# A change to a kernel

A Trainium2 kernel in Tile. Each change is traced through the code before it is run; then its result is given, and at the end why.

## The reference

~~~python
import math
import jax, jax.numpy as jnp
from jax import lax
import numpy as np
D_MODEL = 1024
BATCH = 1
SEQ = 2048
DEPTH = 1
GLA_HEADS = 4
GLA_DK = 64
GLA_DV = 128
GLA_QK_WIDTH = GLA_HEADS * GLA_DK
GLA_WIDTH = GLA_HEADS * GLA_DV
GATE_RANK = 16
GATE_NORMALIZER = 16.0
CHUNK = 64
CONV_WIDTH = D_MODEL // 2
CONV_GROUPS = 8
CONV_K = 3
MIX_WIDTH = GLA_WIDTH + CONV_WIDTH
D_FF = int(math.ceil(8 * D_MODEL / 3 / 256) * 256)
NORM_EPS = 1e-6
COL_Q = GLA_QK_WIDTH
COL_K = GLA_QK_WIDTH
COL_V = GLA_WIDTH
COL_G = GLA_WIDTH
COL_A = GATE_RANK
COL_CB = CONV_WIDTH
COL_CC = CONV_WIDTH
COL_CH = CONV_WIDTH
IN_COLS = COL_Q + COL_K + COL_V + COL_G + COL_A + COL_CB + COL_CC + COL_CH
kernel_name = "hymba_gla_shortconv_block"
def rmsnorm(x, g):
    xf = x.astype(jnp.float32)
    y = xf * lax.rsqrt(jnp.mean(xf * xf, axis=-1, keepdims=True) + NORM_EPS)
    return (y * g.astype(jnp.float32)).astype(x.dtype)
def gla_chunked(q, k, v, log_a):
    bsz, seq, heads, dk = q.shape
    dv = v.shape[-1]
    n_chunks = seq // CHUNK
    def to_chunks(t):
        return t.astype(jnp.float32).reshape(bsz, n_chunks, CHUNK, heads, t.shape[-1]).transpose(1, 0, 3, 2, 4)
    q, k, v, log_a = to_chunks(q), to_chunks(k), to_chunks(v), to_chunks(log_a)
    b = jnp.cumsum(log_a, axis=-2)
    b_last = b[..., -1:, :]
    q_i = q * jnp.exp(b)
    k_i = k * jnp.exp(-b)
    k_s = k * jnp.exp(b_last - b)
    causal = jnp.tril(jnp.ones((CHUNK, CHUNK), dtype=bool))
    scores = jnp.einsum('nbhck,nbhsk->nbhcs', q_i, k_i)
    scores = jnp.where(causal, scores, 0.0)
    o_intra = jnp.einsum('nbhcs,nbhsv->nbhcv', scores, v)
    chunk_kv = jnp.einsum('nbhsk,nbhsv->nbhkv', k_s, v)
    chunk_decay = jnp.exp(b_last[..., 0, :])
    def step(state, inp):
        dec, kv_c = inp
        return dec[..., None] * state + kv_c, state
    state0 = jnp.zeros((bsz, heads, dk, dv), jnp.float32)
    _, state_prev = lax.scan(step, state0, (chunk_decay, chunk_kv))
    o_inter = jnp.einsum('nbhck,nbhkv->nbhcv', q_i, state_prev)
    o = o_intra + o_inter
    return o.transpose(1, 0, 3, 2, 4).reshape(bsz, seq, heads, dv)
def causal_depthwise_conv(u, w):
    seq = u.shape[1]
    u_pad = jnp.pad(u, ((0, 0), (CONV_K - 1, 0), (0, 0)))
    y = w[0] * u_pad[:, 0:seq]
    for j in range(1, CONV_K):
        y = y + w[j] * u_pad[:, j:j + seq]
    return y
def setup_inputs(seed: int = 0) -> dict:
    key = jax.random.key(seed)
    ks = jax.random.split(key, 16)
    f32 = jnp.float32
    n = lambda k, shape, scale: (jax.random.normal(k, shape, f32) * scale)
    return {
        "x": n(ks[0], (BATCH, SEQ, D_MODEL), 1.0),
        "norm1_g": 1.0 + n(ks[1], (DEPTH, D_MODEL), 0.02),
        "w_in": n(ks[2], (DEPTH, D_MODEL, IN_COLS), D_MODEL ** -0.5),
        "w_gate_up": n(ks[3], (DEPTH, GATE_RANK, GLA_QK_WIDTH), GATE_RANK ** -0.5),
        "b_gate": n(ks[4], (DEPTH, GLA_QK_WIDTH), 0.01),
        "gla_norm_g": 1.0 + n(ks[5], (DEPTH, GLA_DV), 0.02),
        "conv_w": n(ks[6], (DEPTH, CONV_K, CONV_WIDTH), CONV_K ** -0.5),
        "w_out": n(ks[7], (DEPTH, MIX_WIDTH, D_MODEL), MIX_WIDTH ** -0.5),
        "norm2_g": 1.0 + n(ks[8], (DEPTH, D_MODEL), 0.02),
        "w_ffn_gate": n(ks[9], (DEPTH, D_MODEL, D_FF), D_MODEL ** -0.5),
        "w_ffn_up": n(ks[10], (DEPTH, D_MODEL, D_FF), D_MODEL ** -0.5),
        "w_ffn_down": n(ks[11], (DEPTH, D_FF, D_MODEL), D_FF ** -0.5),
        "norm_f_g": 1.0 + n(ks[12], (D_MODEL,), 0.02),
    }
def reference(x, norm1_g, w_in, w_gate_up, b_gate, gla_norm_g, conv_w, w_out,
              norm2_g, w_ffn_gate, w_ffn_up, w_ffn_down, norm_f_g):
    bsz, seq, _ = x.shape
    splits = np.cumsum([COL_Q, COL_K, COL_V, COL_G, COL_A, COL_CB, COL_CC])
    for l in range(DEPTH):
        h = rmsnorm(x, norm1_g[l])
        proj = h @ w_in[l]
        p_q, p_k, p_v, p_g, p_a, c_b, c_c, c_h = jnp.split(proj, splits, axis=-1)
        q = p_q.reshape(bsz, seq, GLA_HEADS, GLA_DK) * (GLA_DK ** -0.5)
        k = p_k.reshape(bsz, seq, GLA_HEADS, GLA_DK)
        v = p_v.reshape(bsz, seq, GLA_HEADS, GLA_DV)
        gate_logits = (p_a @ w_gate_up[l] + b_gate[l]).astype(jnp.float32)
        log_a = (jax.nn.log_sigmoid(gate_logits) / GATE_NORMALIZER).reshape(bsz, seq, GLA_HEADS, GLA_DK)
        o = gla_chunked(q, k, v, log_a)
        o = rmsnorm(o, gla_norm_g[l]).astype(x.dtype)
        o = o * jax.nn.silu(p_g.reshape(bsz, seq, GLA_HEADS, GLA_DV))
        o_gla = o.reshape(bsz, seq, GLA_WIDTH)
        u = c_c * c_h
        o_conv = c_b * causal_depthwise_conv(u, conv_w[l])
        mixed = jnp.concatenate([o_gla, o_conv], axis=-1) @ w_out[l]
        x = x + mixed
        h2 = rmsnorm(x, norm2_g[l])
        ffn = (jax.nn.silu(h2 @ w_ffn_gate[l]) * (h2 @ w_ffn_up[l])) @ w_ffn_down[l]
        x = x + ffn
    return rmsnorm(x, norm_f_g)
_drawn_inputs = setup_inputs
def setup_inputs(seed=0):
    import zlib
    import numpy as np
    out = dict(_drawn_inputs(seed))
    spreads = {}
    factors = {'b_gate': 8.0, 'gla_norm_g': 6.834, 'norm2_g': 4.98, 'norm_f_g': 2.887}
    for name, (base, spread) in spreads.items():
        noise = np.random.default_rng([zlib.crc32(name.encode()), seed]).standard_normal(out[name].shape)
        drawn = base * np.exp(spread * noise) if base else spread * noise
        out[name] = __import__('jax').numpy.asarray(drawn.astype(out[name].dtype))
    for name, factor in factors.items():
        out[name] = (out[name] * factor).astype(out[name].dtype)
    return out
~~~

## The kernel

This version passes the check below. Parts that the changes do not touch are left out, as marked.

~~~python
from contextlib import ExitStack, contextmanager
from collections import deque
from functools import partial
from itertools import chain
import concourse.bass as bass
import concourse.tile as tile
from concourse import mybir
from concourse._compat import with_exitstack
from concourse.masks import make_identity
F32 = mybir.dt.float32
F32R = mybir.dt.float32r
U32 = mybir.dt.uint32
I32 = mybir.dt.int32
AF = mybir.ActivationFunctionType
ALU = mybir.AluOpType
PSUM = bass.MemoryType.PSUM
DRAM = bass.MemoryType.DRAM
P = 128
D = 1024
SEQ = 2048
PB = 512
NB = SEQ // PB
KD = D // P
PT = PB // P
HEADS = 4
DFF = 2816
NF = DFF // P
# ... lines 28 to 33 stand in the diff
    ("S3", "T3"), ("S4", "B22"), ("A22", "T4"),
]
LATER = ("B21", "T3", "B22", "T4")
WHOLE = ("T3", "B22", "T4")
C_G1, C_G2, C_GF, C_BG, C_GN, C_CW = 0, 8, 16, 24, 26, 27
N_SMALL = 39
@with_exitstack
def tile_hymba_block(ctx, tc, x, xt, win, wa, wgu, wout, wffn, wdown, wdown_first, small, out):
    nc = tc.nc
    act, dve, pool, pe = nc.scalar, nc.vector, nc.gpsimd, nc.tensor
    def pool_of(name, bufs, **kw):
        return ctx.enter_context(tc.tile_pool(name=name, bufs=bufs, **kw))
    const = pool_of("const", 1)
    opp = pool_of("opp", 28)
    rawp = pool_of("rawp", 2)
    wqp = pool_of("wqp", 4)
    tp = pool_of("tp", 9)
    tiny = pool_of("tiny", 2)
    ps = pool_of("ps", 8, space=PSUM)
    dram = pool_of("dram", 1, space=DRAM)
    mixing = ExitStack()
    mixer = mixing.enter_context(tc.tile_pool(name="mixer", bufs=1))
    mtiny = mixing.enter_context(tc.tile_pool(name="mtiny", bufs=2))
    bx = [mixing.enter_context(tc.tile_pool(name="bx", bufs=11)), None]
    ident = const.tile([P, P], F32, name="ident")
    make_identity(nc, ident)
    ones = const.tile([P, P], F32, name="ones")
    dve.memset(ones[:], 1.0)
    mask = mixer.tile([P, 2, P], F32, name="mask")
    dve.memset(mask[:], 1.0)
    pool.affine_select(
        out=mask[:], in_=mask[:], compare_op=ALU.is_ge, fill=0.0, base=0,
        pattern=[[0, 2], [1, P]], channel_multiplier=-1,
    )
    one_t = ones[:, 0:1]
    eps = const.tile([P, 1], F32, name="eps")
    dve.memset(eps[:], EPS)
    sml = const.tile([P, N_SMALL], F32, name="sml")
    nc.sync.dma_start(sml[:], small)
    minus_bg = const.tile([P, 2], F32, name="minus_bg")
    dve.tensor_scalar(minus_bg[:], sml[:, C_BG : C_BG + 2], -1.0, None, ALU.mult)
    wgu_sb = mixer.tile([96, 256], F32R, name="wgu_sb")
    wa_sb = mixer.tile([P, 23 * 32], F32R, name="wa_sb")
    dve.memset(wa_sb[:].bitcast(F32), 0.0)
    scores = mixer.tile([P, HEADS, P], F32, name="scores")
    dve.memset(scores[:], 0.0)
    carry = mixer.tile([P, 2, P], F32, name="carry")
    state = [mixer.tile([P, P], F32, name=f"state{i}") for i in range(2)]
    halo = mixer.tile([P, 4, 2], F32, name="halo")
    dve.memset(halo[:], 0.0)
    def scratch(name, n):
        return [
            [dram.tile([P, PB], F32, name=f"{name}{b}_{i}") for i in range(n)] for b in range(NB)
        ]
    def made_ahead(name, n):
        return dram.tile([P, PB] if n in WHOLE else [P, 2, PB], F32, name=name)
    s_kq, s_d, s_v, s_g = scratch("sk", 4), scratch("sd", 2), scratch("sv", 4), scratch("sg", 4)
    s_x1 = scratch("sx", KD)
    s_mix = [
        [dram.tile([P, PB] if b < 2 else [P, 2, PB], F32, name=f"sm{b}_{k}") for k in range(4)]
        for b in range(NB)
    ]
    s_conv = {n: [made_ahead(f"sc{n}_{k}", n) for k in range(2)] for _, n in PRODUCTS}
    s_gla = [dram.tile([P, HEADS, 2, PB], F32, name=f"sgla{b}") for b in range(NB)]
    s_act = [
        [
            {
                n: made_ahead(f"sa{half}_{m}_{n}", n)
                for n in ("B11", "B12", "B21", "B22", "T1", "T2", "T3", "T4")
            }
            for m in range(NF // 2)
        ]
        for half in range(2)
    ]
    s_h2 = {n: [dram.tile([P, PB], F32, name=f"sf{n}_{k}") for k in range(4)] for n in LATER}
    s_h2p = {
        n: [made_ahead(f"sh{n}_{k}", n) for k in range(4)] for _, n in PRODUCTS
    }
    s_h1 = {
        n: [made_ahead(f"si{n}_{k}", n) for k in range(4)] for _, n in PRODUCTS
# ... lines 114 to 127 left out
    last_out = []
    unit_splits, unsplit, held, last_plus, with_marks = [], [], [], [], []
    all_plus = []
# ... lines 131 to 144 left out
    def split_in_order(src, hi, lo, gain=None):
# ... lines 146 to 149 left out
        if gain is None:
            late.append(lambda: dve.tensor_tensor(lo, src, top, ALU.subtract))
        else:
            late.append(
# ... lines 154 to 166 left out
    def newton(y, v, l, y0):
        dve.tensor_tensor(l, y0, y0, ALU.mult)
        dve.scalar_tensor_tensor(l, l, -0.5, v, ALU.mult, ALU.mult)
        dve.scalar_tensor_tensor(y, l, 1.5, y0, ALU.add, ALU.mult)
# ... lines 171 to 176 left out
    def position_rstd(n, rbs, *sums):
        s, rb = bank("rs"), bank("rb_ps")
        tot, v, l = [s[:, i * PT : (i + 1) * PT] for i in range(3)]
        y = tiny.tile([P, PT], F32, name="py", tag="py")[:]
        for t in range(PT):
            for i, ssq in enumerate(sums):
# ... lines 183 to 186 left out
        dve.tensor_scalar(v, tot, 1.0 / n, EPS, ALU.mult, ALU.add)
# ... lines 188 to 195 left out
        rbs.append(rb)
    def rsqrt_by_exponent(v, l, y):
        li = l.bitcast(I32)
        dve.tensor_scalar(li, v.bitcast(I32), 1, None, ALU.arith_shift_right)
        dve.tensor_scalar(y.bitcast(I32), li, -1, 0x5F3759DF, ALU.mult, ALU.add)
        for _ in range(3):
            dve.tensor_tensor(l, v, y, ALU.mult)
            dve.scalar_tensor_tensor(l, l, -0.5, y, ALU.mult, ALU.mult)
            dve.scalar_tensor_tensor(y, l, 1.5, y, ALU.add, ALU.mult)
    last_rep = []
    def finish_rstd(v, tot, n, rb=None):
# ... lines 207 to 209 left out
        dve.tensor_scalar(v[:], tot[:], 1.0 / n, EPS, ALU.mult, ALU.add)
        newton((v if rb is None else rb)[:], v[:], l[:], y0[:])
    background = []
    pace, ahead, hurry, steady, hasty = [0], [], [], [], []
    def step():
        while background:
            try:
                next(background[0])
                return
            except StopIteration:
                background.pop(0)
# ... lines 221 to 239 left out
    def unhurried():
        hurry.clear()
        steady.append(True)
# ... lines 243 to 246 left out
    def hastened(steps, n):
        hasty.append(True)
        for i, _ in enumerate(steps):
            if i == n:
                hasty.clear()
            yield
    def h1_paced():
        with_marks.append(True)
# ... lines 255 to 257 left out
    def drain_background(until=lambda: False):
        while background and not until():
# ... lines 260 to 266 left out
    def combine(src, g, rb, put):
        order = [kj for k in range(4) for kj in ((k, 0), (k, 1), (k + 4, 1), (k + 4, 0))]
        ahead, made = deque(), deque()
        def fetch():
            if order:
# ... lines 272 to 274 left out
                ahead.append((k, j, h))
        def quad():
            k, j, h = ahead.popleft()
            fetch()
            with behind(last_plus if with_marks else []):
                return scaled(col(g + k), rb[j], h)
        def keep(*args):
            made.append(args)
            if not with_marks:
                put(*made.popleft())
        def kept():
            while made:
                with behind(last_out + last_plus):
                    put(*made.popleft())
        def subtract(y, a, b):
            with behind(last_plus if with_marks else []):
# ... lines 291 to 325 left out
    def weight_quarter(src):
# ... lines 327 to 330 left out
        else:
            h = wqp.tile([P, 2, PB], F32R, name="wq", tag="wq")
            if n == PB // 2:
                halves.append(h[:, :, n:])
# ... lines 335 to 341 left out
    def raw_weights(src):
# ... lines 343 to 345 left out
        raw_loads.append(load(raw, src))
        return raw
    def unit_weights(src, raw=None, between=()):
# ... lines 349 to 366 left out
        mix(s1, a21, a22, ALU.add)
# ... lines 368 to 383 left out
    def weights_in_step(src, w, after):
# ... lines 385 to 388 left out
        with behind([all_plus[-after]]):
            dve.tensor_tensor(s1, a21, a22, ALU.add)
# ... lines 391 to 395 left out
        with behind(last_out + last_plus):
# ... lines 397 to 399 left out
        with behind(last_out + last_plus):
            w["S4"] = weight_quarter(a12)
        yield
        with behind(last_out + last_plus):
            w["A22"] = weight_quarter(a22)
        yield
    def product_step(o, w, op, k, first):
        n = len(op)
        c = slice(k * P, (k + 1) * P)
        wh, wl = w[:, 0, c], w[:, 1, c]
        xh, xl = op[k][:, 0, :], op[k][:, 1, :]
        pe.matmul(o[:], wh, xh, start=first and k == 0, stop=False, skip_group_check=True)
        pe.matmul(o[:], wh, xl, start=False, stop=False, skip_group_check=True)
        return pe.matmul(o[:], wl, xh, start=False, stop=k == n - 1, skip_group_check=True)
    def unit(src, ops, into=None, onto=None, raw=None, between=(), rest=None, after=None):
# ... lines 415 to 433 left out
        def plus(t, o):
            if ordered:
                queued(dve, lambda: dve.tensor_tensor(t[:], o[:], t[:], ALU.add))
            else:
                with behind(held if rest is not None else []):
                    last_plus[:] = [dve.tensor_tensor(t[:], o[:], t[:], ALU.add)]
                    all_plus.extend(last_plus)
# ... lines 441 to 444 left out
        def copied(name, o, at):
            if onto is not None:
                return plus(onto[at], o)
            t = tt(name) if into is None else into[at]
            last_out[:] = [act.activation(t[:], o[:], AF.Copy)]
# ... lines 450 to 482 left out
    def due(n):
        for o in undivided.pop(n, ()):
            with behind(last_out):
# ... lines 486 to 497 left out
    def row_stats(b):
        ssq = mtiny.tile([P, PT, 2], F32, name="ssq", tag="ssq")
        def fetch(t):
            xs = [bt("xn") for _ in range(2)]
            for e, xn in enumerate(xs):
# ... lines 503 to 507 left out
        for t in range(PT):
# ... lines 509 to 511 left out
            with behind(last_out + held):
                for e, xn in enumerate(xs):
                    act.activation(xn[:], xn[:], AF.Square, accum_out=ssq[:, t, e : e + 1])
            yield
        dve.tensor_tensor(ssq[:, :, 0], ssq[:, :, 0], ssq[:, :, 1], ALU.add)
        squares[b] = ssq
    def rows_rstd(ssq, rb):
        v, l, y = [mtiny.tile([P, PT], F32, name=n, tag=n) for n in ("msq", "rl", "ry")]
        dve.tensor_scalar(v[:], ssq, 1.0 / D, EPS, ALU.mult, ALU.add)
# ... lines 521 to 525 left out
        rb.append(bank("rb_ps"))
# ... lines 527 to 530 left out
    def opening():
# ... lines 532 to 547 left out
        for k in range(KD):
# ... lines 549 to 569 left out
        for k in range(KD):
# ... lines 571 to 579 left out
        ordered.append(True)
# ... lines 581 to 606 left out
        def estimate(b):
            v, l, y = [mtiny.tile([P, PT], F32, name=n, tag=n) for n in ("msq", "rl", "ry")]
            s = squares[b]
            if b == 0:
                queued(
                    dve, lambda: dve.tensor_tensor(s[:, :, 0], s[:, :, 0], s[:, :, 1], ALU.add)
                )
            queued(
                dve,
                lambda: dve.tensor_scalar(v[:], s[:, :, 0], 1.0 / D, EPS, ALU.mult, ALU.add),
# ... lines 617 to 620 left out
        def spread(v, l, y):
            for f in (
                lambda: dve.tensor_tensor(l[:], y[:], y[:], ALU.mult),
                lambda: dve.scalar_tensor_tensor(l[:], l[:], -0.5, v[:], ALU.mult, ALU.mult),
                lambda: dve.scalar_tensor_tensor(v[:], l[:], 1.5, y[:], ALU.add, ALU.mult),
# ... lines 626 to 651 left out
        ops = no_operands()
        def final(n, k, y):
            p = opp.tile([P, 2, PB], F32R, name="op", tag="op")
            ops.setdefault(n, []).append(p)
# ... lines 656 to 671 left out
        def column(u, j, r, k):
# ... lines 673 to 676 left out
            return step3(o[u, j, r], w[u, n], k, p, k == 0, k == KD - 1)
# ... lines 678 to 684 left out
        in_psum = [(k, 0) for k in range(4, KD)]
# ... lines 686 to 722 left out
        with behind([done]):
            for k in range(6, KD):
# ... lines 725 to 730 left out
        for k in range(4, KD):
# ... lines 732 to 734 left out
        with behind([mark]):
            for k in range(KD):
# ... lines 737 to 751 left out
        with behind([done]):
            for k in range(2, KD):
# ... lines 754 to 757 left out
        for k in range(KD):
# ... lines 759 to 762 left out
        with behind([mark]):
            for k in range(KD):
# ... lines 765 to 774 left out
        with behind([mark]):
            for r in range(2):
                for k in range(KD):
# ... lines 778 to 801 left out
    def gate_weights():
        raw = bt("wa", (P, KD, 32))
# ... lines 804 to 812 left out
    def h1_ahead():
        def put(n, k, h):
# ... lines 815 to 819 left out
            for e, y in enumerate((hi, lo)):
# ... lines 821 to 827 left out
        ops = no_operands()
# ... lines 829 to 848 left out
        with tc.issue_after(last_hi[0].ins):
            act.activation(wgu_sb[:], factor[0:96, 0:256], AF.Copy)
        dve.tensor_tensor(
            wgu_sb[low, :], factor[low, 0:256], wgu_sb[low, :].bitcast(F32), ALU.subtract
        )
    def gate(half, ops, mark=None):
        a = bank("a_ps")
        names = "B11", "T1", "B21", "B22"
        with behind([mark] if mark else []):
            for n in names:
                for k in range(4):
                    q = {"B11": 3 * k + 1, "T1": 3 * k, "B21": 2 * k + 13, "B22": 2 * k + 12}[n]
                    w = wa_sb[:, 32 * q : 32 * q + P]
                    for e in range(2):
                        pe.matmul(
                            a[:], w, ops[n][k][:, e, :],
                            start=(n, k, e) == ("B11", 0, 0),
                            stop=n == "B22" and k == 3 and e == 1, skip_group_check=True,
                        )
        if mark:
            yield
        stacks = []
        if half == 0:
            second_factor()
        for j in range(2):
            stack = bx[0].tile([96, PB], F32R, name="a_sb", tag="b")
            r, low = [slice(32 * n, 32 * n + 32) for n in (j, 1 - j)]
            with behind(held):
                act.activation(stack[r, :], a[r, :], AF.Copy)
                act.activation(stack[64:96, :], a[r, :], AF.Copy)
                dve.tensor_tensor(stack[low, :], a[r, :], stack[r, :].bitcast(F32), ALU.subtract)
            stacks.append(stack)
        yield
        for j in range(2):
            small = decays[2 * half + j] = [
                mtiny.tile([P, 2, PT], F32, name=n, tag=n, bufs=4) for n in ("em", "dn", "el")
            ]
            for i in range(2):
                z = bank("z")
                pe.matmul(
                    z[:], wgu_sb[:, i * P : (i + 1) * P], stacks[j][:], start=True, stop=True
                )
                forget_gate(2 * half + j, i, z, *small)
                yield
    def forget_gate(b, i, z, em, dn, el):
        bg = col(C_BG + i)
        t1, t2 = bt("g1"), bt("g2")
        act.activation(t1[:], z[:], AF.Abs, bias=bg)
        act.activation(t2[:], z[:], AF.Relu, bias=minus_bg[:, i : i + 1], scale=-1.0)
        act.activation(t1[:], t1[:], AF.Exp, scale=-1.0)
        act.activation(t1[:], t1[:], AF.Ln, bias=one_t)
        dve.scalar_tensor_tensor(t2[:], t2[:], -1.0, t1[:], ALU.mult, ALU.subtract)
        for t in range(PT):
            s = slice(t * P, (t + 1) * P)
            dve.tensor_tensor_scan(t1[:, s], ones[:], t2[:, s], 0.0, ALU.mult, ALU.add)
        bs = t1.rearrange("p (a b) -> p a b", b=P)
        dd = t2.rearrange("p (a b) -> p a b", b=P)
        act.activation(em[:, i, :], bs[:, :, 63], AF.Exp, scale=1.0 / 16.0)
        dve.tensor_tensor(dd, bs, bs[:, :, 63:64].to_broadcast([P, PT, P]), ALU.subtract)
        act.activation(el[:, i, :], dd[:, :, P - 1], AF.Exp, scale=1.0 / 16.0)
        dve.tensor_tensor(dn[:, i, :], em[:, i, :], el[:, i, :], ALU.mult)
        store(s_d[b][i][:], t2[:])
    def pair_out(y, dst):
        hi = tp.tile([P, PB], F32R, name="hi", tag="t")
        split(y[:], hi[:], y[:].bitcast(F32R))
        store(dst[:, 0, :], hi[:].bitcast(F32))
        store(dst[:, 1, :], y[:])
    def in_proj(half, ops, raw=None, between=(), rest=None):
        def units():
            if half == 0:
                yield unit(win[2], ops, raw=raw, between=between, rest=rest)
            for u in range(0 if half else 3, 12):
                yield unit(win[u], ops, after=2 if half and u < 3 else None)
        units = units()
        for dst, i0 in ((s_kq, 0), (s_kq, 2), (s_v, 0), (s_v, 2)):
            if half == 0 and dst is s_kq:
                continue
            for r, j, c, p in next(units):
                store(dst[2 * half + j][i0 + r][:], settled(c, p)[:])
        for i0 in (0, 2):
# ... lines 929 to 935 stand in the diff
            for r in range(2):
                i = i0 + r
                left = halo[:, i, :]
                for j in range(2):
                    s = tp.tile([P, PB + 2], F32, name="u", tag="t")
                    dve.tensor_tensor(s[:, 2:], ch[r, j][:], cc[r, j][:], ALU.mult)
                    act.activation(s[:, 0:2], left, AF.Copy)
                    left = s[:, PB : PB + 2]
                    y = cc[r, j]
                    act.activation(y[:], s[:, 0:PB], AF.Copy, scale=col(C_CW + i))
                    for n in (1, 2):
                        dve.scalar_tensor_tensor(
                            y[:], s[:, n : n + PB], col(C_CW + 4 * n + i), y[:], ALU.mult, ALU.add
                        )
                if half == 0:
                    act.activation(halo[:, i, :], left, AF.Copy)
            for r, j, c, _ in next(units):
                y = cc[r, j]
                dve.tensor_tensor(y[:], c[:], y[:], ALU.mult)
                dst = s_mix[2 * half + j][i0 + r]
                if half:
                    pair_out(y, dst)
                else:
                    store(dst[:], y[:])
    def gla_half(half):
        chunks = [(b, t) for b in (2 * half, 2 * half + 1) for t in range(PT)]
        with tc.issue_after(last_silu[0].ins):
            tables = act.preload_act_table_set("natural_log_exp_and_others")
        fetched = gla_fetch(*chunks[0])
        yield
        with tc.issue_after(tables.ins):
            cur = gla_scaled(*fetched)
        yield
        o = None
        for n, (b, t) in enumerate(chunks):
            s = gla_scores(b, t, *cur)
            yield
            if n + 1 < len(chunks):
                fetched = gla_fetch(*chunks[n + 1])
            if o is not None:
                yield from gla_finish(*chunks[n - 1], *o)
            o = gla_outputs(b, t, *s)
            if n + 1 < len(chunks):
                cur = gla_scaled(*fetched)
            yield
        yield from gla_finish(b, t, *o)
        done.add((b, t))
        yield
    decays = {}
    done = set()
    def gla_fetch(b, t):
        s = slice(t * P, (t + 1) * P)
        kq, e, vt, g = [bt(n, (P, 4, P)) for n in ("kq", "ee", "vt", "gt")]
        for dst, src in ((kq, s_kq[b]), (e[:, 2:4, :], s_d[b]), (vt, s_v[b]), (g, s_g[b])):
            for i, r in enumerate(src):
                load(dst[:, i, :], r[:, s])
        return kq, e, vt, g
    def gla_scaled(kq, e, vt, g):
        act.activation(e[:, 0:2, :], e[:, 2:4, :], AF.Exp, scale=-1.0 / 16.0)
        act.activation(e[:, 2:4, :], e[:, 2:4, :], AF.Exp, scale=1.0 / 16.0)
        dve.tensor_tensor(kq[:, 0:2, :], kq[:, 0:2, :], e[:, 0:2, :], ALU.mult)
        dve.scalar_tensor_tensor(
            kq[:, 2:4, :], kq[:, 2:4, :], 0.125, e[:, 2:4, :], ALU.mult, ALU.mult
        )
        return kq, e, vt, g
    def gla_scores(b, t, kq, kt, v, g):
        sc = [ps.tile([P, 2, P], F32, name="sc", tag="mm") for _ in range(2)]
        for i in range(2):
            for e in range(2):
                r = slice(64 * e, 64 * e + 64)
                pe.matmul(sc[e][:, i, :], kq[r, i, :], kq[r, 2 + i, :], start=True, stop=True)
        smv = scores.rearrange("p (i e) c -> p e i c", e=2)
        for e in range(2):
            dve.copy_predicated(smv[:, e], mask[:].bitcast(U32), sc[e][:])
        kt_ps = ps.tile([P, 2, P], F32, name="kt_ps", tag="mm")
        for i in range(2):
            pe.transpose(kt_ps[:, i, :], kq[:, i, :], ident[:])
        v_ps = ps.tile([P, HEADS, P], F32, name="v_ps", tag="mm")
        for h in range(HEADS):
            pe.transpose(v_ps[:, h, :], v[:, h, :], ident[:])
        act.activation(kt[:, 0:2, :], kt_ps[:], AF.Copy)
        act.activation(v[:], v_ps[:], AF.Copy)
        if b or t:
            em = decays[b][0]
            for i in range(2):
                act.activation(carry[:, i, :], state[i][:], AF.Copy, scale=em[:, i, t : t + 1])
        return kq, kt, v, g
    def gla_outputs(b, t, kq, kt, v, g):
        first = b == 0 and t == 0
        _, dn, el = decays[b]
        o = [ps.tile([P, 2, P], F32, name="o_ps", tag="mm") for _ in range(2)]
        for i in range(2):
            for e in range(2):
                h = 2 * i + e
                pe.matmul(
                    o[e][:, i, :], scores[:, h, :], v[:, h, :], start=i == 0, stop=first,
                    skip_group_check=True,
                )
        for i in range(0 if first else 2):
            for e in range(2):
                r = slice(64 * e, 64 * e + 64)
                pe.matmul(
                    o[e][:, i, :], kq[r, 2 + i, :], carry[r, i, :], start=False, stop=True,
                    skip_group_check=True,
                )
        if b < NB - 1 or t < PT - 1:
            kv = ps.tile([P, 2, P], F32, name="kv", tag="mm")
            for i in range(2):
                for e in range(2):
                    pe.matmul(
                        kv[64 * e : 64 * e + 64, i, :], kt[:, i, 64 * e : 64 * e + 64],
                        v[:, 2 * i + e, :], start=True, stop=True,
                    )
            for i in range(2):
                last = el[:, i, t : t + 1]
                if first:
                    dve.tensor_scalar(state[i][:], kv[:, i, :], last, None, ALU.mult)
                else:
                    kvs = mtiny.tile([P, P], F32, name="kvs", tag="kvs", bufs=1)
                    dve.tensor_scalar(kvs[:], kv[:, i, :], last, None, ALU.mult)
                    dve.scalar_tensor_tensor(
                        state[i][:], state[i][:], dn[:, i, t : t + 1], kvs[:], ALU.mult, ALU.add
                    )
        ssq, l, y0 = [mtiny.tile([P, HEADS], F32, name=n, tag=n) for n in ("hsq", "hl", "hy")]
        sq = mtiny.tile([P, P], F32, name="sq", tag="rep")
        for h in range(HEADS):
            act.activation(
                sq[:], o[h % 2][:, h // 2, :], AF.Square, accum_out=ssq[:, h : h + 1]
            )
        dve.tensor_scalar(ssq[:], ssq[:], 1.0 / P, EPS, ALU.mult, ALU.add)
        rsqrt(ssq[:], ssq[:], l[:], y0[:])
        osb = bt("osb", (P, HEADS, P))
        parts = osb.rearrange("p (i e) c -> p e i c", e=2)
        factors = ssq.rearrange("p (i e c) -> p e i c", e=2, c=1)
        for e in range(2):
            dve.tensor_tensor(
                parts[:, e], o[e][:], factors[:, e].to_broadcast([P, 2, P]), ALU.mult
            )
        return osb, g
    def gla_finish(b, t, osb, g):
        ot = ps.tile([P, HEADS, P], F32, name="ot", tag="mm")
        for h in range(HEADS):
            pe.transpose(ot[:, h, :], osb[:, h, :], ident[:])
        dve.scalar_tensor_tensor(osb[:], ot[:], col(C_GN), g[:], ALU.mult, ALU.mult)
        yield
        with behind(last_out + last_plus):
            split(osb[:], g[:].bitcast(F32R), osb[:].bitcast(F32R))
        for e, y in enumerate((g, osb)):
            store(s_gla[b][:, :, e, t * P : (t + 1) * P], y[:])
# ... lines 1085 to 1091 stand in the diff
    def sum_squares(ssq, y, first):
        if first:
            act.activation(ssq[:], y, AF.Square)
        else:
            q = tt("q")
            act.activation(q[:], y, AF.Square)
            dve.tensor_tensor(ssq[:], ssq[:], q[:], ALU.add)
    def conv_operands():
        def subtract(y, a, b):
            with behind(last_plus):
                dve.tensor_tensor(y[:], a[:], b[:], ALU.subtract)
        yield from pause(4)
        def divided(y, n, k):
            with behind(last_out + last_plus):
                pair_out(y, s_conv[n][k])
        for k in range(2):
            b11, b12, b22, b21 = [
                tiny.tile([P, PB], F32, name="mx", tag=tag, bufs=bufs)
                for tag, bufs in (("ssx0", 1), ("ssx1", 1), ("rb", 2), ("rb", 2))
            ]
            for y, src in (
                (b11, s_mix[0][k]), (b12, s_mix[1][k]), (b22, s_mix[1][k + 2]), (b21, s_mix[0][k + 2]),
            ):
                load(y[:], src[:])
            yield
            t3 = tt("t3")
            subtract(t3, b22, b12)
            store(s_conv["T3"][k][:], t3[:])
            subtract(b12, b12, b11)
            divided(b11, "B11", k)
            yield
            subtract(b22, b22, b12)
            divided(b12, "T1", k)
            yield
            t4 = tt("t4")
            subtract(t4, b21, b22)
            store(s_conv["T4"][k][:], t4[:])
            divided(b21, "B21", k)
            yield
            divided(b22, "T2", k)
            yield
    def mix_operands():
        for _ in ahead.pop():
            pass
        s_conv["B22"] = s_mix[1][2:4]
        ops = no_operands()
        for _, n in PRODUCTS:
            ops[n] = [(load_undivided if n in WHOLE else load_pair)(p) for p in s_conv[n]]
            if n in WHOLE:
                undivided[n] = ops[n]
        return ops, [[load_pair(s_gla[j][:, k]) for j in range(2)] for k in range(HEADS)]
    def residual(d0):
        y = {}
        for i, (r, j) in enumerate(((0, 0), (1, 1), (0, 1), (1, 0))):
            if d0 or i > 1:
                y[r, j] = tt("y")
            else:
                y[r, j] = tiny.tile([P, PB], F32, name="y", tag="rb")
            load(y[r, j][:], xt[j, :, d0 + r, :])
        return y
    def first_out_proj(y, conv, heads):
        ssq = [
            tiny.tile([P, PB], F32, name=f"ssx{j}", tag=f"ssx{j}", bufs=1) for j in range(2)
        ]
        for d0 in range(0, KD, 2):
            raw = raw_weights(wout[d0 // 2]).rearrange("p a (b e c) -> p (a b) e c", e=2, c=P)
            quads = [raw[:, k : k + 2, e, :] for e, k in ((0, 4), (0, 6), (1, 6), (1, 4))]
            w = unit_weights(None, quads)
            wh = [weight_quarter(raw[:, 0:HEADS, e, :]) for e in range(2)]
            def mul(i, o=None):
                first = o is None
                o = bank() if first else o
                n, m = PRODUCTS[i]
                for k in range(2):
# ... lines 1166 to 1174 stand in the diff
            plus((1, 1), ob)
            due("T3")
            tick()
            mul(2, oa)
            plus((0, 1), oa)
            due("B22")
            o = mul(3)
            tick()
            mul(4, oa)
            plus((1, 1), oa)
            due("T4")
            mul(5, ob)
            plus((0, 1), ob)
            tick()
            mul(6, oa)
            plus((1, 0), oa)
            tick()
            following = residual(d0 + 2) if d0 + 2 < KD else None
            for e in range(2):
                po = [bank() if e or j else o for j in range(2)]
                for k in range(HEADS):
                    c = slice(k * P, (k + 1) * P)
                    for j in range(2):
                        for part in range(2):
                            pe.matmul(
                                po[j][:], wh[e][:, 0, c], heads[k][j][:, part, :],
                                start=k + part == 0 and e + j > 0, stop=False,
                                skip_group_check=True,
                            )
                    for j in range(2):
                        pe.matmul(
                            po[j][:], wh[e][:, 1, c], heads[k][j][:, 0, :], start=False,
                            stop=k == HEADS - 1, skip_group_check=True,
                        )
                    if k % 2:
                        tick()
                for j in range(2):
                    plus((e, j), po[j])
                    store(s_x1[j][d0 + e][:], y[e, j][:])
                    sum_squares(ssq[j], y[e, j][:], d0 + e == 0)
            y = following
        return ssq
# ... lines 1217 to 1240 stand in the diff
                            ys[e, j] = tt("y")
                            load(ys[e, j][:], xt[2 * half + j, :, d0 + e, :])
                for _ in range(1 if d0 == KD - 2 else 2):
                    next(rest if d0 == KD - 2 else ahead, None)
                tick()
            if d0 == 0:
                ssq += [
                    tiny.tile([P, PB], F32, name=f"ssx{j}", tag=f"ssx{j}", bufs=1)
                    for j in range(2)
                ]
            for e in range(2):
                for j in range(2):
                    b, dt = 2 * half + j, d0 + e
                    y = ys[e, j]
                    dve.tensor_tensor(y[:], y[:], o[e, j][:], ALU.add)
                    store(s_x1[b][dt][:], y[:])
                    sum_squares(ssq[j], y[:], dt == 0)
        return ssq
    def h2_first(ssq, ops):
        for _ in range(6):
            yield
        rb = []
        for j in range(2):
            rb.append(tiny.tile([P, PB], F32, name="rb2", tag="rb"))
            column_rstd(ssq[j], D, rb[j])
            yield
        with tc.issue_after(last_exp[0].ins):
            act.preload_act_table_set("silu_and_others")
        def put(n, k, h):
            if n in LATER:
                store(s_h2[n][k][:], h[:])
            else:
                ops[n].append(split_op(h[:]))
        yield from combine(lambda k, j: s_x1[j][k][:], C_G2, rb, put)
    def h2_rest(ops):
        hs = deque()
        order = [(n, k) for n in LATER[:-1] for k in range(4)]
        def fetch():
            if order:
                n, k = order.pop(0)
                h = bt("h")
                load(h[:], s_h2[n][k][:])
                hs.append((n, h))
        for _ in range(4):
            fetch()
        while hs:
            for _ in range(2):
                n, h = hs.popleft()
                ops[n].append(split_op(h[:]))
                fetch()
            yield
        for k in range(4):
            o = opp.tile([P, 2, PB], F32R, name="op", tag="op")
            whole = o[:, 1, :].bitcast(F32)
            load(whole, s_h2[LATER[-1]][k][:])
            ops[LATER[-1]].append(o)
            unsplit.append((whole, o))
    def h2_ahead(ssq):
        rb = []
        for j in range(2):
            yield
            yield from position_rstd(D, rb, ssq[j])
            yield
        def put(n, k, h):
            if n in WHOLE:
                store(s_h2p[n][k][:], h[:])
            else:
                store_split(s_h2p[n][k], h)
        yield from combine(lambda k, j: s_x1[2 + j][k][:], C_G2, rb, put)
    def load_h2():
        ops, loads = no_operands(), raw_loads[-2]
        for _, n in PRODUCTS:
            for k in range(4):
                with tc.issue_after(loads.ins):
                    o = (load_whole if n in WHOLE else load_pair)(s_h2p[n][k])
                ops[n].append(o)
        return ops
    def ffn_up(half, ops):
        for m in range(NF // 2):
            first = half == 1 and m == 0
# ... lines 1321 to 1330 left out
            if half == 1 and m >= LAST_GROUP:
                values.append(("B12", b12))
            values += [("T1", t1), ("T2", t2), ("T3", t3), ("T4", t4)]
            background.insert(0, split_later(s_act[half][m], values))
# ... lines 1335 to 1348 left out
    def ffn_down(half):
# ... lines 1350 to 1352 left out
        for u, m0 in enumerate(GROUPS):
# ... lines 1354 to 1369 left out
            for d0 in range(0, KD, 2):
                src = wdown[4 * u - 4 + d0 // 2] if u else wdown_first[d0 // 2]
                if u == 0 and d0 == 2:
# ... lines 1373 to 1375 left out
                if u == 0:
                    for d in (d0, d0 + 1):
                        if d < KD - 1:
                            pair = opp.tile([P, 2, PB], F32, name="y", tag="op")
                        for j in range(2):
                            y[d, j] = pair[:, j, :] if d < KD - 1 else bt("y")[:]
                    unit(src, ops, {(r, j): y[d0 + r, j] for r in range(2) for j in range(2)})
                    continue
                xs = []
                if u < 3:
                    for d in (d0, d0 + 1):
                        xs.append((y[d, u - 1], bt("x1")))
                        load(xs[-1][1][:], s_x1[2 * half + u - 1][d][:])
                if last and half and d0 == KD - 2:
                    last_unit(src, ops, [act_op(half, m, "B12") for m in ms], y, ssq)
                    break
                onto = {(r, j): y[d0 + r, j] for r in range(2) for j in range(2)}
                unit(src, ops, onto=onto, raw=None if d0 else raw)
                for r, j in ((0, 0), (1, 1), (0, 1), (1, 0)):
                    yy = onto[r, j]
                    if last and half:
                        sum_squares(ssq[j], yy, j not in begun)
                        begun.add(j)
                    elif last:
                        store(s_x1[2 * half + j][d0 + r][:], yy)
                for yy, x1 in xs:
                    dve.tensor_tensor(yy, x1[:], yy, ALU.add)
        if half == 0:
            ahead[:] = [finish_later(half)]
    def finish_later(half):
        for j in range(2):
            ssq = tiny.tile([P, PB], F32, name="ssx0", tag="ssx0", bufs=1)
            for d in range(KD):
# ... lines 1409 to 1415 left out
            for d in range(KD):
# ... lines 1417 to 1421 left out
    def last_unit(src, ops, b12, y, ssq):
# ... lines 1423 to 1450 left out
        def factors(part, *between):
            n = parts[part][2] // P
            tot = totals[part]
            v, y0 = [tiny.tile([P, PT], F32, name="py", tag="py")[:, 0:n] for _ in range(2)]
            l = tot[:, PT : PT + n]
            between = iter(between)
            then(dve, lambda: dve.tensor_scalar(v, tot[:, 0:n], 1.0 / D, EPS, ALU.mult, ALU.add))
# ... lines 1458 to 1463 left out
            then(dve, lambda: dve.scalar_tensor_tensor(v, l, 1.5, y0, ALU.add, ALU.mult))
# ... lines 1465 to 1510 left out
        def taken(part, r, o):
            j, _, n = parts[part]
            s = sl(part)
            d = KD - 2 + r
            yy = y[d, j][:, s]
            then(dve, lambda: dve.tensor_tensor(yy, o[:, 0:n], yy, ALU.add))
            then(act, lambda: act.activation(q[j, r][:, s], yy, AF.Square))
        def gained_in(part, r):
            then(act, lambda: gain(KD - 2 + r, parts[part][0], sl(part)))
        def summed(part, r, eng):
            j, _, n = parts[part]
            s = sl(part)
            then(
                eng,
                lambda: eng.tensor_tensor(ssq[j][:, s], ssq[j][:, s], q[j, r][:, s], ALU.add),
            )
        for d in range(KD - 2):
# ... lines 1528 to 1534 left out
        summed("j0", 0, dve)
        gained_in("j0", 0)
        taken("j0", 1, columns_of("j0", 1))
        summed("j0", 1, dve)
        gained_in("j0", 1)
        taken("p0", 0, columns_of("p0", 0))
        summed("p0", 0, dve)
# ... lines 1542 to 1545 left out
        summed("p0", 1, dve)
# ... lines 1547 to 1576 left out
    ops, raw, between, steps, rest = opening()
    hurry.append(True)
    background.extend(
# ... lines 1580 to 1585 left out
    ops = load_pairs(s_h1)
    ahead.append(conv_operands())
    background.extend([pause(3), hastened(gla_half(0), 14), gate(1, ops)])
# ... lines 1589 to 1594 left out
    ahead.append(h2_ahead(ssq))
# ... lines 1596 to 1600 left out
    for half in range(2):
# ... lines 1602 to 1607 left out
_OUTS = [((NB, P, KD, PB), "float32")]
def _layout(i):
# ... lines 1610 to 1624 left out
    wa = np.zeros((P, KD, 32), w.dtype)
    wa[:, :, :16] = w[:, a : a + 16].reshape(KD, P, 16).transpose(1, 0, 2)
# ... lines 1627 to 1632 left out
    def stream(m, n, group):
        t = np.stack([tiles(m, d * P) for d in range(KD)])
        t = t.reshape(KD // group, group, -1, P, P).transpose(0, 2, 1, 3, 4).reshape(n, 16, P, P)
        return t.transpose(0, 2, 1, 3).reshape(n, P, 4, PB)
    wd = np.asarray(i["w_ffn_down"])[0]
    def down(m0, n):
        us = []
        for d0 in range(0, KD, 2):
            t0, t1 = [tiles(wd, (d0 + e) * P)[2 * m0 : 2 * (m0 + n)] for e in range(2)]
            us.append(np.stack([t0[0::2], t0[1::2], t1[1::2], t1[0::2]]))
# ... lines 1643 to 1653 left out
    return {
        "x": c(x),
        "xt": c(x.reshape(NB, PB, KD, P).transpose(0, 3, 2, 1)),
# ... lines 1657 to 1665 left out
def kernel(**inputs):
# ... lines 1667 to 1674 left out
    for name in _INS:
        a = given[name]
        arrays[f"in_{name}_dram"] = a
        args.append(
            nc.dram_tensor(
# ... lines 1680 to 1682 left out
    for i, (shape, dtype) in enumerate(_OUTS):
        dt = _mybir.dt.from_np(_np.dtype(dtype))
        args.append(nc.dram_tensor(f"out_{i}_dram", shape, dt, kind="ExternalOutput").ap())
# ... lines 1686 to 1690 left out
~~~

## The check

Each version is built for the chip and then run in the instruction-level simulator with its race detector on. The run must end, and the outputs must be finite and agree with the reference within bounds. A version can fail by a data race, a semaphore race, a deadlock, NaN or inf, wrong values, a read of memory that it has not written, or a refusal by the build. The simulator fills memory that was never written with NaN and refuses most reads of bytes that still belong to an earlier tile. Tile gives a tile its slot at its first write; tiles of one tag take their slots in the order in which the code first writes them, while other ready work may be reordered; a deadlock over slots is found when the kernel is built.

## Change 1, to the kernel above

~~~diff
--- before.py
+++ after.py
@@ -28,6 +28,7 @@
 GROUPS = (0, 2, 5, 8)
 LAST_GROUP = GROUPS[-1]
 EARLY = 7
+LATE_HEADS = 4, 5, 6, 7, 0, 1, 2, 3
 EPS = 1e-6
 PRODUCTS = [
     ("A11", "B11"), ("S1", "T1"), ("S2", "T2"), ("A12", "B21"),
@@ -929,7 +930,7 @@
             for r, j, c, p in next(units):
                 store(s_g[2 * half + j][i0 + r][:], silu(c, p)[:])
         if half:
-            background.append(gla_half(half))
+            background.append(hastened(gla_half(half), 9))
         for i0 in (0, 2):
             cc = {(r, j): settled(c, p) for r, j, c, p in next(units)}
             ch = {(r, j): c for r, j, c, _ in next(units)}
@@ -1085,7 +1086,7 @@
     def plain_weights(src, n):
         raw = rawp.tile([P, 4, PB], F32, name="raw", tag="raw")
         load(raw[:, 0:n, :], src)
-        for i in range(n):
+        for i in (n // 2 + i if i < n // 2 else i - n // 2 for i in range(n)):
             h = weight_quarter(raw[:, i, :])
             for k in range(4):
                 yield h[:, 0, k * P : (k + 1) * P], h[:, 1, k * P : (k + 1) * P]
@@ -1166,9 +1167,10 @@
                     product_step(o, w[n], conv[m], k, first)
                 return o
             def plus(at, o):
-                last_plus[:] = [dve.tensor_tensor(y[at][:], o[:], y[at][:], ALU.add)]
-                last_out[:] = last_plus
-                all_plus.extend(last_plus)
+                summed = dve.tensor_tensor(y[at][:], o[:], y[at][:], ALU.add)
+                all_plus.append(summed)
+                if d0 == 0:
+                    last_plus[:] = last_out[:] = [summed]
             oa = mul(0)
             plus((0, 0), oa)
             ob = mul(1)
@@ -1217,24 +1219,24 @@
     def build_mix():
         def pair(b, k):
             return load_pair(s_gla[b][:, k] if k < HEADS else s_mix[b][k - HEADS])
-        return [[pair(2 + j, k) for j in range(2)] for k in range(KD)]
+        return {k: [pair(2 + j, k) for j in range(2)] for k in LATE_HEADS}
     def out_proj(ops, ahead, rest):
         ssq, half = [], 1
         ws = chain.from_iterable(plain_weights(wout[u], 4) for u in range(4))
         for d0 in range(0, KD, 2):
             o = {(e, j): bank() for e in range(2) for j in range(2)}
-            for k in range(KD):
+            for n, k in enumerate(LATE_HEADS):
                 for e in range(2):
                     wh, wl = next(ws)
                     for j in range(2):
                         m = ops[k][j]
-                        pe.matmul(o[e, j][:], wh, m[:, 0, :], start=k == 0, stop=False)
+                        pe.matmul(o[e, j][:], wh, m[:, 0, :], start=n == 0, stop=False)
                         pe.matmul(o[e, j][:], wh, m[:, 1, :], start=False, stop=False)
                     for j in range(2):
                         pe.matmul(
-                            o[e, j][:], wl, ops[k][j][:, 0, :], start=False, stop=k == KD - 1
+                            o[e, j][:], wl, ops[k][j][:, 0, :], start=False, stop=n == KD - 1
                         )
-                if k == 3:
+                if n == 3:
                     ys = {}
                     for e in range(2):
                         for j in range(2):
~~~

### Trace

1. The hunks in order.
- `LATE_HEADS = 4, 5, 6, 7, 0, 1, 2, 3`: a new constant.
- `in_proj`: `gla_half(1)` goes into `background` inside `hastened(..., 9)`. This touches the `hasty` list and the pace of the "b" and "mm" tags.
- `plain_weights`: the four slots of `raw` are visited in another order. This touches tag "wq".
- `first_out_proj.plus`: `last_plus` and `last_out` are set only for `d0 == 0`; `all_plus` still always grows.
- `build_mix`: a dict in `LATE_HEADS` order. This touches the order of tag "op".
- `out_proj`: the contraction runs over `enumerate(LATE_HEADS)`, and start, stop and the `ys` loads go by `n`.

2. Does the weight order match the operand order? `first_out_proj` views the same `wout[u]` as `"p a (b e c) -> p (a b) e c"` with e=2 and c=128. So slot a of `raw` holds k=2a and 2a+1, each with e=0,1: four tiles of 128 columns. With n=4 the new expression gives i=0→2, 1→3, 2→0, 3→1. `next(ws)` therefore yields slot 2: (k4,e0),(k4,e1),(k5,e0),(k5,e1); slot 3: k6,k7; slot 0: k0,k1; slot 1: k2,k3. The consumer takes k=4,5,6,7,0,1,2,3 with e inside. First trip: k=4 gets slot 2 columns 0:256. Middle trip n=4: k=0 gets slot 0. Last trip: k=3 gets slot 1 columns 256:512. The pairing is exact. Each group uses 8×2=16 yields, which is one `wout[u]`, so the next d0 starts on a fresh one. The only printed call is `plain_weights(wout[u], 4)`; an odd n would break the permutation, but none is printed.

3. Is the dict legal for its reader? The printed reads are `ops[k][j]`, with integer keys 0 to 7 all present. `pair(2+j, k)` still selects `s_gla[b][:, k]` for k<4 and `s_mix[b][k-4]` otherwise. For b=2,3 the tile is `[P, 2, PB]`, as `load_pair` took before. The call site is left out; the printed consumer only indexes.

4. PSUM groups. The four tiles `o[e, j]` come from `bank()`. At n=0 the `wh` matmul with the high part has `start=n == 0`, so the written bits of that bank are cleared first; then `start=False` accumulates. The stop comes at n=7 on the `wl` matmul, the last into each bank. A leftover `k == 0` start would have wiped half the sum at n=4; both flags were moved to `n`. The Trainium skill's PSUM page says that a start matmul clears bits over the whole 2 KiB bank, and each o has its own tile. Only the order of an fp32 sum changes. Legality and shapes are unchanged.

5. `if n == 3` builds `ys` once per d0, after four trips as before. The reads of `ys[e, j]` come after the loop. Had it stayed `k == 3` it would run at n=7, still in time; the move keeps the old place.

6. Do the "op" slots still close? The mix operands take 16 of 28 slots. `h2_first` adds split operands only for names outside `LATER`: three names (B11, T1, T2) of four, 12, so 28 are full. In the last group, d0=6, `h2_rest` runs once per trip and allocates two. At n=0 the matmuls of k=4 are the last readers of two pairs, so two slots are released before the two new writes in code order. The same holds at n=1 with k=5, up to n=5: 12 freed, 12 taken. At n=6 the seventh `next` takes four for B22's successor T4 while 14 are freed. The loads for the last two then need k=3's release at n=7. Is that a cycle? The n=7 matmuls read `ops[3]`, loaded long ago, and weights of slot 1, whose `raw` load precedes these loads in the code. Nothing printed makes n=7 wait for a T4 load. `build_mix` also loads in `LATE_HEADS` order, so allocation order and release order agree even if slots rotate. Had the loads kept 0..7 while use began at 4, the oldest tiles would be freed last; the hunk avoids that.

7. Do the gla results exist when `build_mix` loads them? The whole list is built in one call, so no load moves before a store across that call. Inside it, the s_mix loads now go first; s_mix[2] and s_mix[3] are stored by `pair_out` in `in_proj(1)`, and s_gla comes last. The drain before the call is among left-out lines. A faster gla traces its stores earlier, never later, so this access becomes safer.

8. `hastened(gla_half(1), 9)`. `gla_half` yields 2 before the loop, 2 at n=0, 3 for each of seven further chunks, and 2 at the end: 27. So i reaches 9 and `hasty.clear()` runs. The earlier `hastened(gla_half(0), 14)` precedes gate(1) in the list and `step` works on `background[0]` until it ends, so the two flags are not open together. Could the earlier steps read before a write? The append follows the k, q, v and g stores of half 1, while gate(1), queued ahead, fills `decays[2]` and `decays[3]`. Correct.

9. Extra gla steps beside conv units and PSUM. A gla step's tiles sc, kt_ps and v_ps (4) are all read before its yield; o_ps and kv (3) likewise, o ending in `osb`; `ot` is read before the yield in `gla_finish`. No bank is held across a yield, so running steps sooner does not add to the standing banks. On "b", the steps' own order is unchanged: kq, ee, vt, gt for two chunks plus osb, 9 of 11. The table preload waits on `last_silu[0]`, and the conv code after the append uses only Copy on ScalarE. How `hasty` alters `tick` is left out.

10. `plus` in `first_out_proj`. For d0=2,4,6 the lists keep a `d0 == 0` instruction. `with behind(last_out + last_plus)` then queues later work behind an older instruction, a weaker edge. Do these edges carry data? Tile traces the true accesses: y is read by `sum_squares` and `store` through tracked tiles. In `gla_finish` the split reads `osb`, written by a tracked op just before. `last_plus[:] = last_out[:] = [summed]` fills both lists; `d0` is the loop variable at the call. Could freer order deadlock over slots? Tags "wq" and "t" keep their first-write order, and fewer edges add no cycle to the dependences; the left-out `unit_weights` lines hide the finest interleaving.

11. Weighing. No printed line gives a mismatch in weights, flags or operands. The riskiest new access is `h2_rest` taking "op" slots as `LATE_HEADS` trips free them. The remaining doubt is a scheduling deadlock from the weaker edges or the hastened steps. The forecast is that the version will pass.

Verdict before the run: it passes the check (chance of passing: 84 in 100).

### Result

The version passed the check. It also gave the right result on a Trainium2 chip.

## Why change 1 passed

A near version gave wrong values:

~~~text
output 0 (1, 2048, 1024): relative error 9.808e-01 (under 2e-2 is asked for); farthest at (0, 1364, 627): 12.348628044128418 for -8.863494873046875
~~~

From that version to this one:

~~~diff
--- before.py
+++ after.py
@@ -1087,5 +1087,5 @@
         raw = rawp.tile([P, 4, PB], F32, name="raw", tag="raw")
         load(raw[:, 0:n, :], src)
-        for i in range(n):
+        for i in (n // 2 + i if i < n // 2 else i - n // 2 for i in range(n)):
             h = weight_quarter(raw[:, i, :])
             for k in range(4):
~~~

The place where this change could most easily break is the pairing of weights with operands in `out_proj`. The loop now runs `for n, k in enumerate(LATE_HEADS)`, so `ops[k]` starts at k=4. `next(ws)` has no key; it hands over whatever `plain_weights` yields next.

The view in `first_out_proj`, `"p a (b e c) -> p (a b) e c"`, shows that slot a of `raw` holds k=2a and 2a+1, each for e=0 and 1. The line `for i in (n // 2 + i if i < n // 2 else i - n // 2 for i in range(n))` with n=4 visits slots 2, 3, 0, 1. That gives k=4 to 7 and then 0 to 3, the order of `LATE_HEADS`. One call yields 16 pairs, just what one d0 takes, so each d0 starts a fresh `wout[u]`.

The near version kept `range(n)`. There k=4 met the weights of k=0, and every product was paired four places off, with legal shapes and no hazard. Its message fits: finite values, relative error 9.808e-01, farthest at position 1364. That position lies in block 2 (1024 to 1535), and `out_proj` has `half = 1`, blocks 2 and 3.

The PSUM flags moved too: `start=n == 0` and `stop=n == KD - 1` keep one start per bank. By the Trainium skill's PSUM page, a later start would clear the written bits over the whole bank, and the sum would be overwritten.

The trace in hindsight. The forecast was right. Step 2 decided it: slots 2, 3, 0, 1 against k=4 to 7, 0 to 3, and the near version confirms that this line is what holds the values.

Step 9 is false in "kq, ee, vt, gt for two chunks plus osb, 9 of 11". At `gla_fetch(*chunks[n + 1])` the earlier chunk still holds both `osb` and its `g`, which `gla_finish` reads afterwards. The count is 4+4+2=10 of 11, which still fits.

Steps 7, 8, 9 and 10 rested partly on left-out lines: the drain before `build_mix`, `tick`, and `unit_weights`. Step 6 took the callers of `out_proj` and `h2_rest` on trust. The pass settles the doubt about a deadlock from weaker edges or hastened steps; the right result on the chip covers the rest.

To carry over. When a contraction loop is reordered and its weights come from a generator without keys, run the generator's order by hand against the new index order for a whole group, and check that the start and stop flags follow the loop position rather than the index.
